# A change to a kernel

A Trainium2 kernel in raw Bass. Each change is traced through the code before it is run; then its result is given, and at the end why.

## The inputs

From the reference program:

~~~python
D_MODEL = 1024
BATCH = 1
SEQ = 2048
DEPTH = 2
GRID_W = 64
CTX_LEN = 256
HEAD_DIM = 64
N_Q_HEADS = 12
N_KV_HEADS = 4
Q_PER_KV = N_Q_HEADS // N_KV_HEADS
ATTN_W = N_Q_HEADS * HEAD_DIM
KV_W = N_KV_HEADS * HEAD_DIM
ROPE_THETA = 10000.0
ROPE_PAIRS = HEAD_DIM // 4
Q_BLOCK = 128
N_FGROUPS = 4
FGROUP_W = 64
FNET_W = N_FGROUPS * FGROUP_W
EVEN_MIX_W = ATTN_W + FNET_W
EVEN_IN_W = 2 * ATTN_W + 2 * KV_W + 2 * FNET_W
EVEN_SPLITS = [ATTN_W, 2 * ATTN_W, 2 * ATTN_W + KV_W, 2 * ATTN_W + 2 * KV_W, 2 * ATTN_W + 2 * KV_W + FNET_W]
MLSTM_HEADS = 4
MLSTM_HEAD_DIM = 256
MLSTM_W = MLSTM_HEADS * MLSTM_HEAD_DIM
CHUNK = 128
N_GATES = 4 * MLSTM_HEADS
ODD_IN_W = 5 * MLSTM_W + N_GATES
ODD_SPLITS = [MLSTM_W, 2 * MLSTM_W, 3 * MLSTM_W, 4 * MLSTM_W, 5 * MLSTM_W]
N_EVEN = (DEPTH + 1) // 2
N_ODD = DEPTH // 2
ALPHA = (2.0 * DEPTH) ** 0.25
BETA = (8.0 * DEPTH) ** -0.25
EPS = 1e-6
kernel_name = 'hybrid_gqa_fnet_mlstm_prefix_dit'
_drawn_inputs = setup_inputs
def setup_inputs(seed: int = 0) -> dict:
    key = jax.random.key(seed)
    ks = jax.random.split(key, 17)
    nrm = lambda k, shape, std: jax.random.normal(k, shape, jnp.float32) * std
    lin = jnp.linspace(3.0, 6.0, MLSTM_HEADS, dtype=jnp.float32)
    zer = jnp.zeros((MLSTM_HEADS,), jnp.float32)
    gate_base = jnp.concatenate([zer, lin, zer, lin])
    return {
        'x': nrm(ks[0], (BATCH, SEQ, D_MODEL), 1.0),
        'c': nrm(ks[1], (BATCH, D_MODEL), 1.0),
        'ctx': nrm(ks[2], (BATCH, CTX_LEN, D_MODEL), 1.0),
        'c_ctx': nrm(ks[3], (D_MODEL,), 1.0),
        'ada_w': nrm(ks[4], (DEPTH, D_MODEL, 3 * D_MODEL), 0.5 * D_MODEL ** -0.5),
        'ada_b': nrm(ks[5], (DEPTH, 3 * D_MODEL), 0.02),
        'post_ln_gain': 1.0 + nrm(ks[6], (DEPTH, D_MODEL), 0.02),
        'post_ln_bias': nrm(ks[7], (DEPTH, D_MODEL), 0.02),
        'even_w_in': nrm(ks[8], (N_EVEN, D_MODEL, EVEN_IN_W), D_MODEL ** -0.5),
        'even_q_gain': 1.0 + nrm(ks[9], (N_EVEN, HEAD_DIM), 0.02),
        'even_k_gain': 1.0 + nrm(ks[10], (N_EVEN, HEAD_DIM), 0.02),
        'even_f_gain': 1.0 + nrm(ks[11], (N_EVEN, N_FGROUPS, FGROUP_W), 0.02),
        'even_w_fmix': nrm(ks[12], (N_EVEN, N_FGROUPS, FGROUP_W, FGROUP_W), FGROUP_W ** -0.5),
        'even_w_out': nrm(ks[13], (N_EVEN, EVEN_MIX_W, D_MODEL), BETA * EVEN_MIX_W ** -0.5),
        'odd_w_in': nrm(ks[14], (N_ODD, D_MODEL, ODD_IN_W), D_MODEL ** -0.5),
        'odd_gate_bias': gate_base + nrm(ks[15], (N_ODD, N_GATES), 0.1),
        'odd_w_out': nrm(ks[16], (N_ODD, MLSTM_W, D_MODEL), BETA * MLSTM_W ** -0.5),
    }
def setup_inputs(seed=0):
    import zlib
    import numpy as np
    out = dict(_drawn_inputs(seed))
    spreads = {}
    factors = {'even_q_gain': 8.0, 'even_k_gain': 8.0, 'even_f_gain': 21.807}
    for name, (base, spread) in spreads.items():
        noise = np.random.default_rng([zlib.crc32(name.encode()), seed]).standard_normal(out[name].shape)
        drawn = base * np.exp(spread * noise) if base else spread * noise
        out[name] = __import__('jax').numpy.asarray(drawn.astype(out[name].dtype))
    for name, factor in factors.items():
        out[name] = (out[name] * factor).astype(out[name].dtype)
    return out
~~~

## The kernel

This version passes the check below. Parts that the changes do not touch are left out, as marked.

~~~python
from contextlib import ExitStack
import numpy as np
import concourse.bass as bass
from concourse import mybir
F32 = mybir.dt.float32
F32R = mybir.dt.float32r
ALU = mybir.AluOpType
ACT = mybir.ActivationFunctionType
AX = mybir.AxisListType
P = 128
D = 1024
KD = D // P
SEQ, CTX = 2048, 256
T = SEQ + CTX
NT = T // P
CT = CTX // P
LT = SEQ // P
GRID_W = 64
HD = 64
NQ, NKV = 12, 4
QPK = NQ // NKV
QW, KVW, FW = NQ * HD, NKV * HD, 256
MH, MD = 4, 256
W0_COLS = 2560
W1_COLS = 5 * D
CH = 512
# ... lines 27 to 31 left out
VW = HD
class Memory:
    def __init__(self, nc):
        self.nc, self.stack, self.all, self.sems = nc, ExitStack(), ExitStack(), []
    def sb(self, name, shape, dt=F32):
        return self.stack.enter_context(self.nc.sbuf_tensor(name, shape, dt))
    def ps(self, name, shape=(P, 512)):
        return self.stack.enter_context(self.nc.psum_tensor(name, list(shape), F32))
    def sem(self, name, count=None):
        new = [self.nc.alloc_semaphore(name if count is None else f"{name}{i}") for i in range(count or 1)]
        self.sems += new
        return new[0] if count is None else new
# ... lines 44 to 46 left out
    def end(self):
        self.stack.close()
        self.stack = ExitStack()
        if self.sems:
            self.nc.all_engine_barrier()
            self.nc.clear_and_free_semaphores(self.sems)
            self.nc.all_engine_barrier()
            self.sems = []
class Steps:
    def __init__(self, eng, sem, base=0):
        self.eng, self.sem, self.base, self.n = eng, sem, base, 0
# ... lines 58 to 68 left out
        self.wbuf, self.bias = m.sb(tag + "w", [P, nbuf, KD // 2, CH]), m.sb(tag + "bias", [1, 2, CH])
        self.rows, self.grow = m.sb(tag + "rows", [P, CH]), m.sb(tag + "grow", [2, CH])
# ... lines 71 to 74 left out
        self.row_out, self.stored, self.done = m.sem(tag + "row_out"), m.sem(tag + "stored"), m.sem(tag + "done")
# ... lines 76 to 117 left out
    def store(self, act, n):
        l, c = self.chunks[n]
        if self.turns[n]:
            return
        r = n - sum(self.turns[:n])
        act.wait_ge(self.row_mm, r + 1)
        act.wait_ge(self.stored, 16 * r)
        self.nc.scalar.activation(self.grow[:], self.prow[0:2, :], ACT.Copy).then_inc(self.row_out, 1)
        act.wait_ge(self.row_out, r + 1)
        act.dma_start(self.s["gates"][l, :, (c - 4) * CH:(c - 3) * CH], self.grow[:]).then_inc(self.stored, 16)
# ... lines 128 to 135 left out
    def all_stored(self, act):
        act.wait_ge(self.stored, 16 * (len(self.chunks) - sum(self.turns)))
# ... lines 138 to 192 left out
        self.gain_ld, self.ld, self.stored = m.sem("hq_gain_ld"), m.sem("hq_ld", 3), m.sem("hq_stored")
        self.const, self.table_done, self.sq_done, self.ss_done = (m.sem("hq_" + n) for n in ("const", "table", "sq", "ss"))
        self.eps_done, self.rs_done, self.px_done, self.turn_done = (m.sem("hq_" + n) for n in ("eps_d", "rs_d", "px_d", "turn_d"))
# ... lines 196 to 200 left out
    def load(self, sp, t):
        if t >= 3:
            sp.wait_ge(self.sq_done, t - 2)
            sp.wait_ge(self.px_done, t - 2)
            sp.wait_ge(self.table_done, t - 2)
        sp.dma_start(self.x[:, t % 3, 0:QW], self.s["proj0"][t * P:(t + 1) * P, 0:QW]).then_inc(self.ld[t % 3], 16)
        sp.dma_start(self.rope[:, t % 3], self.a["rope"][t * P:(t + 1) * P]).then_inc(self.ld[t % 3], 16)
    def loaded(self, eng, t):
        eng.wait_ge(self.ld[t % 3], 32 * (t // 3) + 32)
    def store(self, sp, t):
        sp.wait_ge(self.hi_done, t + 1)
        sp.wait_ge(self.lo_done, t + 1)
        pairs = self.s["q"].rearrange("(i e) (w d) n -> e w d i n", e=2, w=2)
        for e in range(2):
            for w, part in enumerate((self.hi, self.lo)):
                sp.dma_start(pairs[e, w, :, :, t * P:(t + 1) * P],
                             part[e * HD:(e + 1) * HD].rearrange("p b i n -> p (b i) n").bitcast(F32)).then_inc(self.stored, 16)
# ... lines 218 to 228 left out
    def constants(self, dve):
        self.nc.vector.memset(self.eps[:], HD * EPS).then_inc(self.const, 1)
        self.nc.vector.memset(self.power[:], -0.5).then_inc(self.const, 1)
# ... lines 232 to 249 left out
    def sums(self, dve, t):
        dve.wait_ge(self.sq_done, t + 1)
        if t >= 2:
            dve.wait_ge(self.rs_done, t - 1)
        self.nc.vector.tensor_reduce(self.ss[:, t % 2].rearrange("p (s h) -> p s h", s=3), self.sq, AX.X, ALU.add).then_inc(self.ss_done, 1)
# ... lines 255 to 264 left out
        V, px, turn = self.nc.vector, self.px, self.turn
# ... lines 266 to 284 left out
class GateRows:
    def __init__(self, nc, m, s, cols, dec, room, tp, hf):
        self.nc, self.s, self.cols, self.dec, self.tp, self.hf = nc, s, cols, dec, tp, hf
# ... lines 288 to 307 left out
        self.end = (slice(P - 1, P), slice(0, 1))
# ... lines 309 to 314 left out
    def load(self, sp):
        for d in range(2):
            for kind, row in enumerate((8 + 4 * d, 4 * d)):
                for g in range(4):
                    src = self.s["graw"][32 * g + row:32 * g + row + MH, :].rearrange("h (c n) -> (h c) n", n=P)
                    sp.dma_start(self.parts[d][kind][:, g, :], src).then_inc(self.ld, 16)
# ... lines 321 to 372 left out
    def scans(self, dve):
        V, do = self.nc.vector, self.do
        for d in range(2):
            dve.wait_ge(self.f_sum[d], 2)
            dve.wait_ge(self.i_sum[d], 2)
            step = 1 if d == 0 else -1
# ... lines 379 to 388 left out
        V, do, FW, BW = self.nc.vector, self.do, self.FW, self.BW
# ... lines 390 to 407 left out
        V = self.nc.vector
# ... lines 409 to 424 left out
        for sem in self.hf:
# ... lines 426 to 432 left out
    def columns(self, dve):
        V, do, cols = self.nc.vector, self.do, self.cols
# ... lines 435 to 440 left out
def projections(nc, m, a, s, keep, layer, cols=None, dec=None):
# ... lines 442 to 444 left out
    NCH = (W0_COLS, W1_COLS)[layer] // CH
    GATED = (3, 6)[layer]
    NAR = CH if L0 else CH // 2
    steps = [(c, t) for c in range(NCH) for t in range(0 if L0 or c < 4 else CT, NT)]
# ... lines 449 to 451 left out
    K, RING, NST, NACC, PIECES, NX = len(steps), 3 if L0 else 4, 3, 3, 2, 3
# ... lines 453 to 487 left out
    out_done, out_act, stored, warm_done = m.sem(tag + "out"), m.sem(tag + "out_act"), m.sem(tag + "stored", NST), m.sem(tag + "warm_d")
# ... lines 489 to 504 left out
    with nc.Block() as block:
        @block.sync
        def _(sp):
# ... lines 508 to 515 left out
            for k, (c, t) in enumerate(steps):
# ... lines 517 to 525 left out
                if turned_q[k]:
                    row, token = c * CH - C1_Q + (k - pair_of[k]) * 2 * P, (steps[pair_of[k]][1] - CT) * P
# ... lines 528 to 691 left out
        def _(dve):
# ... lines 693 to 721 left out
            def out_of_psum(k):
# ... lines 723 to 728 left out
                st = stage[:, k % NST, :]
# ... lines 730 to 836 left out
class SecondProjection:
# ... lines 838 to 842 left out
    def __init__(self, nc, m, a, s):
        self.nc, self.a, self.s, self.stack, self.rows = nc, a, s, ExitStack(), ExitStack()
# ... lines 845 to 917 left out
    def w_add(self, eng, p, i, parts=range(4)):
# ... lines 919 to 938 left out
        if p is not None and i in self.SUMS:
# ... lines 940 to 953 left out
    def constants(self, pool):
        self.nc.gpsimd.memset(self.half[:], -0.5).then_inc(self.ready, 1)
        self.nc.gpsimd.memset(self.eps[:], EPS).then_inc(self.ready, 1)
# ... lines 957 to 965 left out
        V, p, x = self.nc.vector, i % 2, self.x[:, i % 2, :]
# ... lines 967 to 977 left out
def queries_and_sums(nc, m, a, s, keep, w):
    tag, NX, RING, NH, NACC, NST = "pa_", 2, 4, 4, 3, 3
    TOK, PAIRS, LAT = w.tokens, w.pairs, w.latent
# ... lines 981 to 984 left out
    sums = m.sb(tag + "sums", [P, 2, 4, P])
# ... lines 986 to 991 left out
    hi_done, lo_done, mm_done, out_done, stored = m.sem(tag + "hi"), m.sem(tag + "lo"), m.sem(tag + "mm"), m.sem(tag + "out"), m.sem(tag + "stored", NST)
# ... lines 993 to 1006 left out
    with nc.Block() as block:
        @block.sync
        def _(sp):
# ... lines 1010 to 1012 left out
            def rows(pair):
# ... lines 1014 to 1025 left out
            def query_out(k):
                pair, step = divmod(k, 4)
                sp.wait_ge(out_done, k + 1)
                row, token = step * 2 * P, (TOK[2 * pair] - CT) * P
# ... lines 1030 to 1186 left out
        def _(pe):
# ... lines 1188 to 1205 left out
            def query_step(k):
                pair, step = divmod(k, 4)
# ... lines 1208 to 1236 left out
def seven_products(nc, m, s, keep, w, cols, dec):
# ... lines 1238 to 1255 left out
    stored = m.sem(tag + "stored", 4)
# ... lines 1257 to 1269 left out
    with nc.Block() as block:
        @block.sync
        def _(sp):
            def store(kind, u):
                p, pair = UNITS[u]
                t = w.tokens[2 * pair] + kind // 2
                width = CH // 2 if gated[u] else CH
                at = w.COLUMNS[p] + kind % 2 * width
                finished(sp, kind, u)
                sp.dma_start(s["proj1"][t * P:(t + 1) * P, at:at + width], out[:, kind, 0:width]).then_inc(stored[kind], 16)
# ... lines 1280 to 1305 left out
        def _(act):
            def load(g):
                u, i = divmod(g, 7)
                if g >= NSTG:
                    act.wait_ge(lo_done, g - NSTG + 1)
                act.dma_start(stg[:, g % NSTG].rearrange("p k n -> p (k n)"), s["hsum"][UNITS[u][1], w.ROWS[i]]).then_inc(ld[g % NSTG], 16)
# ... lines 1312 to 1369 left out
        def _(pool):
# ... lines 1371 to 1373 left out
            def gate(kind, u):
# ... lines 1375 to 1377 left out
                G.tensor_tensor(o[:, Z], o[:, Z], f[:, Z], ALU.mult).then_inc(z_done[kind], 1)
                pool.wait_ge(z_done[kind], n + 1)
                G.tensor_tensor(o[:, O], o[:, Z], f[:, O], ALU.mult).then_inc(gate_done[kind], 1)
# ... lines 1381 to 1467 left out
        def _(pe):
            for j in range(N):
                u, i = divmod(j, 7)
                p = UNITS[u][0]
                if gate_step(j) == 22:
                    gr.turned(pe, keep["ident"])
# ... lines 1474 to 1483 left out
def second_projection(nc, m, a, s, keep, cols, dec, w):
    w.weights(m)
    outer, m.stack = m.stack, ExitStack()
    queries_and_sums(nc, m, a, s, keep, w)
    m.free()
    w.rows.close()
    seven_products(nc, m, s, keep, w, cols, dec)
    m.free()
    m.stack = outer
    m.end()
# ... lines 1494 to 1497 left out
def over_turns(eng, count, before, body, after=None):
# ... lines 1499 to 1506 left out
    if after:
        after()
def tile(fn, count, n, p, v, step):
    q = (p + step) % 2
# ... lines 1511 to 1516 stand in the diff
    WIDE = C_GATE - QW
    V_AT, U_AT = C_V - QW, C_U - QW
    raw = m.sb("hd_raw", [P, NR_RAW, WIDE])
    rope = m.sb("hd_rope", [P, NR_RAW, 2, 32])
    table = m.sb("hd_table", [P, 2, 2, HD])
    sq = m.sb("hd_sq", [P, NS, HD])
    ss, rs = m.sb("hd_ss", [P, 2, NS]), m.sb("hd_rs", [P, 2, NS])
    eps, half = m.sb("hd_eps", [P, NS]), m.sb("hd_half", [P, NS])
    px = m.sb("hd_px", [P, 2, NKV, HD])
    turn = m.sb("hd_turn", [P, NKV, HD])
# ... lines 1527 to 1543 stand in the diff
            def load(n):
                sp.dma_start(raw[:, n % NR_RAW, :], s["proj0"][n * P:(n + 1) * P, QW:C_GATE]).then_inc(ld[n % NR_RAW], 16)
                sp.dma_start(rope[:, n % NR_RAW], a["rope"][n * P:(n + 1) * P]).then_inc(ld[n % NR_RAW], 16)
            load(0)
            sp.dma_start(mod.sel[:], a["mod_sel"]).then_inc(mod.const, 16)
            sp.dma_start(mod.sil[:], s["sil"]).then_inc(mod.const, 16)
            for n in range(NR_RAW):
# ... lines 1551 to 1557 stand in the diff
                    sp.wait_ge(un_done, NU * (n + 1))
                    sp.wait_ge(table_done, n + 1)
# ... lines 1560 to 1571 stand in the diff
                act.wait_ge(ld[n % NR_RAW], 32 * (n // NR_RAW) + 32)
                if n >= 2:
                    act.wait_ge(rs_done, n - 1)
                if n:
                    act.wait_ge(sq_done, n)
                r = raw[:, n % NR_RAW, :]
                nc.scalar.activation(vres[:, n].rearrange("p h d -> p (h d)"), r[:, V_AT:U_AT], ACT.Copy)
                for i in range(NS):
                    at = i * HD if i < NKV else U_AT + (i - NKV) * HD
                    x = nc.scalar.activation(sq[:, i, :], r[:, at:at + HD], ACT.Square, accum_out=ss[:, n % 2, i:i + 1])
                x.then_inc(sq_done, 1)
            def high_part(n):
                act.wait_ge(tk_done, n + 1)
                nc.scalar.activation(kres[:, 0:NKV, n * P:(n + 1) * P], four(tk[n % 2]), ACT.Copy).then_inc(khi_done, 1)
            act.dma_start(gk[:], a["qk_gain"][:, QW:QW + HD].broadcast_to([P, HD])).then_inc(gain_ld, 16)
            act.dma_start(gf[:], a["f_gain"].broadcast_to([P, FW])).then_inc(fgain_ld, 16)
            squares(0)
            for n in range(NT):
                if n + 1 < NT:
                    squares(n + 1)
                if n:
# ... lines 1593 to 1601 stand in the diff
            def tables(n):
                pool.wait_ge(ld[n % NR_RAW], 32 * (n // NR_RAW) + 32)
                if n >= 2:
                    pool.wait_ge(px_done, n - 1)
                nc.gpsimd.tensor_tensor(table[:, n % 2].rearrange("p c (i d) -> p c i d", i=2), rope[:, n % NR_RAW].unsqueeze(2).broadcast_to([P, 2, 2, 32]),
                                        gk[:].rearrange("p (i d) -> p i d", i=2).unsqueeze(1).broadcast_to([P, 2, 2, 32]), ALU.mult).then_inc(table_done, 1)
            def norms(n):
# ... lines 1609 to 1612 left out
                    pool.wait_ge(un_done, NU * (n - 1))
                nc.gpsimd.tensor_tensor(rs[:, p], ss[:, p], eps[:], ALU.add).then_inc(eps_done, 1)
                pool.wait_ge(eps_done, n + 1)
                nc.gpsimd.tensor_tensor(rs[:, p], rs[:, p], half[:], ALU.pow).then_inc(rs_done, 1)
# ... lines 1617 to 1622 stand in the diff
            norms(0)
            for n in range(NT):
                if n + 1 < NT:
# ... lines 1626 to 1631 stand in the diff
        def _(dve):
# ... lines 1633 to 1641 stand in the diff
                if n:
                    dve.wait_ge(turn_done, 2 * n)
                x = raw[:, n % NR_RAW, 0:KVW].rearrange("p (h d) -> p h d", d=HD)
                V.tensor_tensor(px[:], x.unsqueeze(1).broadcast_to([P, 2, NKV, HD]),
                                table[:, p].unsqueeze(2).broadcast_to([P, 2, NKV, HD]), ALU.mult).then_inc(px_done, 1)
# ... lines 1647 to 1652 left out
            def scaled(n):
                p = n % 2
                dve.wait_ge(turn_done, 2 * n + 2)
                dve.wait_ge(rs_done, n + 1)
                if n >= 2:
                    dve.wait_ge(tk_done, n - 1)
                V.tensor_tensor(rot[:, p], turn[:].unsqueeze(2).broadcast_to([P, NKV, 2, HD]),
                                rs[:, p, 0:NKV].unsqueeze(2).unsqueeze(3).broadcast_to([P, NKV, 2, HD]), ALU.mult).then_inc(rot_done, 1)
            def normal(n):
# ... lines 1662 to 1664 left out
                for i in range(NU):
                    V.scalar_tensor_tensor(un[:, p, i * HD:(i + 1) * HD], raw[:, n % NR_RAW, U_AT + i * HD:U_AT + (i + 1) * HD],
                                           rs[:, p, NKV + i:NKV + i + 1], gf[:, i * HD:(i + 1) * HD], ALU.mult, ALU.mult).then_inc(un_done, 1)
            def low_part(n):
                dve.wait_ge(khi_done, n + 1)
                V.tensor_tensor(kres[0:HD, NKV:2 * NKV, n * P:(n + 1) * P], four(tk[n % 2])[0:HD],
                                kres[0:HD, 0:NKV, n * P:(n + 1) * P].bitcast(F32), ALU.subtract).then_inc(klo_done, 1)
            dve.wait_ge(gain_ld, 16)
            V.tensor_scalar(gk[:], gk[:], float(HD) ** 0.5, None, ALU.mult).then_inc(g_done, 1)
# ... lines 1674 to 1676 left out
            V.tensor_scalar(gf[:], gf[:], float(HD) ** 0.5, None, ALU.mult).then_inc(gf_done, 1)
            dve.wait_ge(gf_done, 1)
            for n in range(NT):
                if n:
                    products(n)
                    turned(n)
                scaled(n)
# ... lines 1684 to 1690 stand in the diff
            for n in range(NT):
                p = n % 2
                pe.wait_ge(rot_done, n + 1)
                if n >= 2:
                    pe.wait_ge(klo_done, n - 1)
                    pe.wait_ge(khi_done, n - 1)
# ... lines 1697 to 1708 stand in the diff
    LAT = NP > 1
    TOTAL = NKV * NB
    RING, QB = 6, 2 if LAT else TOTAL
    U = 3 if LAT else 1
# ... lines 1713 to 1719 left out
    qa, qb = m.sb(tag + "qa", [P, QB, W], F32R), m.sb(tag + "qb", [P, QB, W], F32R)
    qx = m.sb(tag + "qx", [P, QB, W], F32R) if LAT else qa
    e = m.sb(tag + "e", [P, RING, 2, W])
    mx = m.sb(tag + "mx", [P, NX])
    negm = m.sb(tag + "negm", [P, QB, nq], F32R)
    acc_d, acc_p = m.sb(tag + "acc_d", [P, 2, W]), m.sb(tag + "acc_p", [P, 2, W])
    asum, ot = m.sb(tag + "asum", [P, 2, W]), m.sb(tag + "ot", [P, 2, W])
    rden = m.sb(tag + "rden", [P, nq])
    NO = 2 if LAT else TOTAL
    o = m.sb(tag + "o", [P, NO, nq, HD])
    fold, ones = m.sb(tag + "fold", [P, P]), m.sb(tag + "ones", [P, 1])
    st = [m.ps(tag + f"st{i}", (P, 2, 512)) for i in range(2)]
    slots = [m.ps(tag + f"sx{i}") for i in range(3)]
    acc = m.ps(tag + "acc")
    fo = slots[2]
    NSX = 3 if LAT else 2
    assert not LAT or (NX + 1) % NSX == 0 and NX % NSX == 2
    fold_ld, ones_done, zero_done = m.sem(tag + "fold_ld"), m.sem(tag + "ones"), m.sem(tag + "zero")
    x_ld, q_ld, row_ld = (m.sem(tag + x, QB) for x in ("x_ld", "q_ld", "row_ld"))
    sx_mm, sx_max, negm_done = m.sem(tag + "sx_mm"), m.sem(tag + "sx_max"), m.sem(tag + "negm")
    st_mm, e_done, pv_mm = m.sem(tag + "st_mm"), m.sem(tag + "e"), m.sem(tag + "pv_mm")
    add_d, add_p, comb_done, asum_done = (m.sem(tag + x) for x in ("add_d", "add_p", "comb", "asum"))
    ot_done, fold_mm, rden_done, o_done = (m.sem(tag + x) for x in ("ot", "fold_mm", "rden", "o"))
    stored = m.sem(tag + "stored", 2)
    fixed = lambda n: isinstance(n, int)
    def over_blocks(eng, body):
# ... lines 1746 to 1749 left out
        V = NB // 2
        for g in range(NKV):
# ... lines 1752 to 1760 left out
    use = lambda n, v: (v if LAT else 0)
    pair = lambda p, j: (NP * p + j) % RING
    prev_p = lambda p, back: (p - back) % 2 if LAT else p - back
    with nc.Block() as block:
        @block.sync
        def _(sp):
            sp.dma_start(fold[:], a["fold"]).then_inc(fold_ld, 16)
            def load_x(n, p):
                h = n // nb
                cols = bass.ds((q0 + (n % nb) * nq) * P, W)
                sp.dma_start(qx[:, p, :].bitcast(F32), s["q"][bass.ds(h, 1), :, cols].rearrange("h p n -> p (h n)")).then_inc(x_ld[p], 16)
            def load(n, p):
                h = n // nb
                cols = bass.ds((q0 + (n % nb) * nq) * P, W)
                sp.dma_start(qa[:, p, :].bitcast(F32), s["q"][bass.ds(h, 1), :, cols].rearrange("h p n -> p (h n)")).then_inc(q_ld[p], 16)
                sp.dma_start(qb[0:HD, p, :].bitcast(F32), s["q"][bass.ds(h, 1), 0:HD, cols].rearrange("h p n -> p (h n)")).then_inc(q_ld[p], 16)
            def row(n, p):
                sp.wait_ge(negm_done, n + 1)
                if fixed(n) and n == 0:
                    sp.wait_ge(zero_done, 1)
                for i in range(nq):
                    sp.dma_start(qb[HD:HD + 1, p, i * P:(i + 1) * P].bitcast(F32), negm[:, p, i:i + 1].bitcast(F32)).then_inc(row_ld[p], 16)
            def store(n, p):
                sp.wait_ge(o_done, n + 1)
                h = n // nb
                rows = bass.ds((q0 + (n % nb) * nq) * P, W)
                sp.dma_start(s["attn"][rows, bass.ds(h * HD, HD)].rearrange("(t p) d -> p t d", p=P), o[:, p % NO]).then_inc(stored[p % 2], 16)
            for n in range(QB):
                if LAT:
                    load_x(n, n)
                load(n, n)
            if LAT:
                row(0, 0)
            def body(g, n, p, v, nxt):
                more = LAT and not (fixed(n) and n + 2 >= TOTAL)
                if more:
                    sp.wait_ge(sx_mm, (n + 1) * NX)
                    load_x(n + 2, p)
                if LAT and nxt is not None:
                    row(n + 1, 1 - p)
                if not (fixed(n) and n == 0):
                    store(n - 1, prev_p(p, 1))
                if more:
                    sp.wait_ge(st_mm, (n + 1) * NP)
# ... lines 1805 to 1810 left out
        def _(act):
            def weights(n, p, j):
                k = n * NP + j
                act.wait_ge(st_mm, k + 1)
                if not (fixed(k) and k < RING):
                    act.wait_ge(pv_mm, k - RING + 1)
                    if not LAT:
                        act.wait_ge(asum_done, k - RING + 1)
# ... lines 1819 to 1824 left out
                nc.scalar.activation(e[:, pair(p, j), :, :], st[(NP * p + j) % 2][:, :, 0:W], ACT.Exp).then_inc(e_done, 1)
            def out(n, p):
                act.wait_ge(pv_mm, (n + 1) * NP)
                if not (fixed(n) and n < 2):
                    act.wait_ge(fold_mm, n - 1)
                nc.scalar.activation(ot[:, p % 2, :], acc[:, 0:W], ACT.Copy).then_inc(ot_done, 1)
# ... lines 1831 to 1838 left out
        def _(pool):
            nc.gpsimd.memset(ones[:], 1.0).then_inc(ones_done, 1)
            def sums(n, p):
# ... lines 1842 to 1867 left out
        def _(dve):
# ... lines 1869 to 1875 left out
            def bias(n, p, v):
                dve.wait_ge(sx_max, (n + 1) * NX)
                if not (fixed(n) and n < QB):
                    dve.wait_ge(row_ld[p], v * (16 * nq))
                V.tensor_reduce(negm[:, p, :], mx[:].rearrange("p (s c) -> p s c", s=nq), AX.X, ALU.max, negate=True).then_inc(negm_done, 1)
# ... lines 1881 to 1889 left out
            def norm(n, p, v):
                dve.wait_ge(fold_mm, n + 1)
                V.reciprocal(rden[:], fo[:, 0:nq * (HD + 1)].rearrange("p (s d) -> p s d", s=nq)[:, :, HD]).then_inc(rden_done, 1)
                dve.wait_ge(rden_done, n + 1)
                if LAT and not (fixed(n) and n < 2):
                    dve.wait_ge(stored[p % 2], v * 16)
                V.tensor_tensor(o[:, p % NO], fo[:, 0:nq * (HD + 1)].rearrange("p (s d) -> p s d", s=nq)[:, :, 0:HD],
                                rden[:].unsqueeze(2).broadcast_to([P, nq, HD]), ALU.mult).then_inc(o_done, 1)
# ... lines 1898 to 1930 left out
        def _(pe):
            mm = nc.tensor.matmul
            def high_scores(n, p, v, g, x):
                if x == 0:
                    pe.wait_ge(x_ld[p], (v + 1) * 16) if LAT else pe.wait_ge(q_ld[p], 32)
                if not (fixed(n) and n == 0 and x < NSX):
                    pe.wait_ge(sx_max, n * NX + (min(x - 1, 0) if LAT and x < NSX else x + 1 - NSX))
                if LAT and x == 2 and not (fixed(n) and n < 3):
                    pe.wait_ge(o_done, n - 2)
                lo, width = spans[x % NS]
                i = x // NS
                mm(slots[x % NSX][:, 0:width], qx[:, p, i * P:(i + 1) * P], kres[:, g, lo:lo + width], start=True, stop=True).then_inc(sx_mm, 1)
            def scores(g, n, p, v, j):
# ... lines 1944 to 1950 left out
                for t in range(2):
                    keys = slice((2 * j + t) * P, (2 * j + t + 1) * P)
# ... lines 1953 to 1955 left out
            def values(g, n, p, j):
                pe.wait_ge(e_done, n * NP + j + 1)
                if j == 0 and not (fixed(n) and n == 0):
                    pe.wait_ge(ot_done, n)
                for t in range(2):
                    y = mm(acc[t * HD:(t + 1) * HD, 0:W], vres[:, 2 * j + t, g, :], e[:, pair(p, j), t, :], start=(j == 0), stop=(j == NP - 1))
                y.then_inc(pv_mm, 1)
            def folded(n, p):
# ... lines 1964 to 1969 left out
                for i in range(nq):
                    at, cols = i * (HD + 1), slice(i * P, (i + 1) * P)
# ... lines 1972 to 2018 left out
class OutWeights:
    def __init__(self, nc, m, layer, w, depth):
        tag = f"ow{layer}_"
        self.nc, self.w, self.tag, self.depth = nc, w, tag, depth
        self.whi, self.wlo = m.sb(tag + "whi", [P, KD, D], F32R), m.sb(tag + "wlo", [P, KD, D], F32R)
        self.wst = m.sb(tag + "wst", [P, depth, D])
    def signals(self, m):
        self.ld, self.hi, self.lo = m.sem(self.tag + "ld", self.depth), m.sem(self.tag + "hi"), m.sem(self.tag + "lo")
    def load(self, eng, k):
        if k >= self.depth:
            eng.wait_ge(self.lo, k - self.depth + 1)
        eng.dma_start(self.wst[:, k % self.depth], self.w[k * P:(k + 1) * P, :]).then_inc(self.ld[k % self.depth], 16)
# ... lines 2031 to 2036 left out
def fourier(nc, m, a, s, keep, out_weights):
    jobs = ((0, CT, "dft_ctx"), (CT, LT, "dft_lat"))
    H, Q = LT // 2, LT // 4
# ... lines 2040 to 2050 left out
    pg, py, po = m.ps("fo_pg"), [m.ps(f"fo_py{i}") for i in range(2)], [m.ps(f"fo_po{i}") for i in range(2)]
# ... lines 2052 to 2054 left out
    y_mm, y_out, back_out, o_mm, o_out, stored = m.sem("fo_y_mm"), m.sem("fo_y_out"), m.sem("fo_back_out"), m.sem("fo_o_mm"), m.sem("fo_o_out"), m.sem("fo_stored", NO)
    out_weights.signals(m)
    sums = [(0, 0, H + 1), (0, 1, H + 2)] + [(1, r, r) for r in (0, 8, 4, 2, 6, 1, 3, 5, 7)]
# ... lines 2058 to 2062 left out
    with nc.Block() as block:
        @block.sync
        def _(sp):
# ... lines 2066 to 2073 left out
            for n, (y, flip) in enumerate(outs):
# ... lines 2075 to 2077 left out
                rows = s["four"][0:CTX] if j == 0 else s["four"][CTX:T]
# ... lines 2079 to 2181 left out
        def _(pe):
# ... lines 2183 to 2203 left out
            for y, (j, r, slot) in enumerate(sums):
# ... lines 2205 to 2214 left out
                for h in range(2):
                    cols = slice(h * P, (h + 1) * P)
# ... lines 2217 to 2228 left out
def mixer_out(nc, m, a, s, keep, layer, out, out_weights, following=None):
# ... lines 2230 to 2251 left out
    nrm_done, fin_done, stored, ready, h_sum = m.sem(tag + "nrm"), m.sem(tag + "fin"), m.sem(tag + "stored", 2), m.sem(tag + "ready"), m.sem(tag + "hsum")
    acc_out = m.sem(tag + "acc_out")
    first = lambda n: isinstance(n, int) and n == 0
    with nc.Block() as block:
        @block.sync
        def _(sp):
            def constants():
                for i in range(2 if L0 else 1):
                    sp.dma_start(gate[:, i, :], s["gates"][layer, i:i + 1, :].broadcast_to([P, D])).then_inc(const, 16)
                sp.dma_start(gain[:], a["post_gain"][layer:layer + 1].broadcast_to([P, D])).then_inc(const, 16)
                sp.dma_start(beta[:], a["post_bias"][layer:layer + 1].broadcast_to([P, D])).then_inc(const, 16)
            def inputs(n, p, v):
                sp.wait_ge(y_done[p], v)
                rows = bass.ds((n + t0) * P, P)
# ... lines 2266 to 2305 left out
        def _(pool):
# ... lines 2307 to 2309 left out
            def post(n, p, v):
# ... lines 2311 to 2318 left out
                rows = out[bass.ds(n * P, P), :]
# ... lines 2320 to 2338 left out
        def _(dve):
            K = 3
            def sums(n, p, v):
# ... lines 2342 to 2356 left out
            def norm(n, p, v):
                c = Steps(dve, chain, n * K + 2)
                dve.wait_ge(rstd_done, n + 1)
                c.did(nc.vector.tensor_scalar(r[:], r[:], mv[:, 0:1], rstd[:], ALU.subtract, ALU.mult))
                c.wait()
                dve.wait_ge(stored[p], 16 * v)
                nc.vector.tensor_tensor(fin[:, p, :], r[:], gain[:], ALU.mult).then_inc(nrm_done, 1)
                assert c.n + 2 == K
# ... lines 2365 to 2413 left out
def mlstm(nc, m, a, s, keep, cols, dec, out_weights):
# ... lines 2415 to 2434 left out
    dw_done, sw_done, in_mm, st_mm, up_mm, vw_done = (m.sem("ml_" + x) for x in ("dw_d", "sw_d", "in", "st", "up", "vw_d"))
    inter_done, total_done, den_done, h_done, up_done = (m.sem("ml_" + x) for x in ("inter_d", "total_d", "den_d", "h_d", "up_d"))
    zeroed = m.sem("ml_zeroed")
    stored = [m.sem(f"ml_stored{i}") for i in range(RING)]
# ... lines 2439 to 2444 left out
    before = [sum(fresh[:u]) for u in range(NU + 1)]
    bank = lambda u: 0 if u <= NU // 2 else u % 2
# ... lines 2447 to 2449 left out
    with nc.Block() as block:
        @block.sync
        def _(sp):
            sp.dma_start(mask[:], a["mask"].rearrange("d p n -> p d n")).then_inc(const, 16)
            sp.wait_ge(ready, 2)
            def load(d, p, c, latent):
                rows = slice(c * P, (c + 1) * P)
                sp.dma_start(kb[:, d, p, :], s["proj1"][rows, C1_K:C1_K + D]).then_inc(ld[d][p], 16)
                if latent:
                    tokens = slice((c - CT) * P, (c - CT + 1) * P)
                    sp.dma_start(qt[:, d, p], s["qt"][:, tokens].rearrange("(k p) n -> p k n", p=P)).then_inc(ld[d][p], 16)
                    sp.dma_start(bound[:, d, p], s["mrow"][d * MH:(d + 1) * MH, rows].unsqueeze(0).broadcast_to([P, MH, P])).then_inc(ld[d][p], 16)
                sp.dma_start(vb[:, d, p, :, 0:MD], s["proj1"][rows, C1_V:C1_V + D].rearrange("p (h n) -> p h n", n=MD)).then_inc(ld[d][p], 16)
# ... lines 2463 to 2472 left out
        def _(pool):
# ... lines 2474 to 2484 left out
            def store(g):
                v, p, d = groups[g]
                pool.wait_ge(h_done, (g + 1) * MH)
                rows = chunk(v, p, d) - CT
                pool.dma_start(s["h"][d, rows * P:(rows + 1) * P, :], h[:, g % RING, :]).then_inc(stored[g % RING], 16)
# ... lines 2490 to 2597 left out
        def _(pe):
# ... lines 2599 to 2618 left out
            def scores(u):
                v, p, d, hh, c = units[u]
                if not fresh[u]:
                    return
                pe.wait_ge(tr_out, u + 1)
                if before[u] >= 2:
                    pe.wait_ge(sc_out, before[u] - 1)
                for k in range(2):
                    x = mm(psc[u % 2][:, 0:P], kt[:, u % 3, k, :], qt[:, d, p, 2 * hh + k, :], start=(k == 0), stop=(k == 1))
                x.then_inc(sc_mm, 1)
            def outputs(u):
# ... lines 2630 to 2642 left out
                x.then_inc(st_mm, 1)
# ... lines 2644 to 2646 left out
            for u in range(NU):
                if u + 1 < NU:
                    turned(u + 1)
                scores(u)
# ... lines 2651 to 2655 left out
def laid_out(x, c, ctx, c_ctx, ada_w, ada_b, post_ln_gain, post_ln_bias, even_w_in, even_q_gain, even_k_gain,
# ... lines 2657 to 2659 left out
    a["c_cols"] = np.stack([c[0].reshape(KD, P).T, c_ctx.reshape(KD, P).T], -1)
# ... lines 2661 to 2666 left out
    a["qk_gain"] = np.concatenate([even_q_gain] * NQ + [even_k_gain] * NKV, 1)
# ... lines 2668 to 2681 left out
    for kind, row in ((0, 0), (1, 8), (2, 4), (3, 12)):
        wg[:, row:row + MH] = w[:, 5 * D + kind * MH:5 * D + (kind + 1) * MH]
        gb[row:row + MH, 0] = odd_gate_bias[0, kind * MH:(kind + 1) * MH]
    a["w_gate"], a["gate_bias"] = wg, gb
    return {n: np.ascontiguousarray(np.asarray(v)) for n, v in a.items()}
def tables():
    t = {"ident": np.eye(P)}
    t["mod_sel"] = np.concatenate([np.tile(np.eye(32)[:, 0:2], (4, 1)), np.eye(P)[:, 0:1] * (np.arange(32) < 2)], 1)
    t["fold"] = np.concatenate([np.concatenate([np.eye(HD)] * 2), np.zeros((P, P - HD))], 1)
# ... lines 2691 to 2694 left out
    rope = np.zeros((T, 2, 32))
# ... lines 2696 to 2709 left out
def program(nc, a, out):
    m = Memory(nc)
    dram = lambda name, shape: nc.dram_tensor(name, list(shape), F32, kind="Internal").ap()
    s = {
        "gates": dram("s_gates", (2, 2, D)),
        "sil": dram("s_sil", (P, KD, 32)),
        "proj0": dram("s_proj0", (T, W0_COLS)),
        "un": dram("s_un", (T, FW)),
        "q": dram("s_q", (NQ, P, T)),
        "attn": dram("s_attn", (T, QW)),
        "four": dram("s_four", (T, FW)),
        "x1": dram("s_x1", (T, D)),
        "hsum": dram("s_hsum", (NT // 2, 7, P, CH)),
        "proj1": dram("s_proj1", (T, 4 * D)),
        "qt": dram("s_qt", (D, SEQ)),
        "graw": dram("s_graw", (P, T)),
        "mrow": dram("s_mrow", (2 * MH, T)),
# ... lines 2727 to 2729 left out
    keep = {}
    for name, shape in (("mod", [P, 2, 2, NT, KD]), ("ident", [P, P])):
        keep[name] = m.all.enter_context(nc.sbuf_tensor("keep_" + name, shape, F32))
    modulation(nc, m, a, s, keep)
    projections(nc, m, a, s, keep, 0)
    kres, vres = m.sb("kres", [P, 2 * NKV, T], F32R), m.sb("vres", [P, NT, NKV, VW])
# ... lines 2736 to 2743 stand in the diff
    out_weights = OutWeights(nc, m, 0, a["w_out0"], 2)
    weights_stack, m.stack = m.stack, ExitStack()
    fourier(nc, m, a, s, keep, out_weights)
    m.end()
    second = SecondProjection(nc, m, a, s)
    mixer_out(nc, m, a, s, keep, 0, s["x1"], out_weights, second)
    weights_stack.close()
    cols, dec = m.sb("cols", [P, 2, 4, MH, NT]), m.sb("dec", [P, 2 * MH * NT])
    scan_stack, m.stack = m.stack, ExitStack()
    second_projection(nc, m, a, s, keep, cols, dec, second)
    out_weights = OutWeights(nc, m, 1, a["w_out1"], 1)
    weights_stack, m.stack = m.stack, ExitStack()
    mlstm(nc, m, a, s, keep, cols, dec, out_weights)
    m.end()
    mixer_out(nc, m, a, s, keep, 1, out[0], out_weights)
# ... lines 2759 to 2772 left out
~~~

## The check

Each version is built for the chip and then run in the instruction-level simulator with its race detector on. The run must end, and the outputs must be finite and agree with the reference within bounds. A version can fail by a data race, a semaphore race, a deadlock, NaN or inf, wrong values, a read of memory that it has not written, or a refusal by the build. The simulator fills memory that was never written with NaN and refuses most reads of bytes that still belong to an earlier tile. The race detector takes semaphore waits and drains, with what follows from them, as order. Queue order serves between TensorE's matmuls and transposes, except in the row-tile case below; on another engine it does not order a compute instruction's write after an earlier compute instruction's read, whatever the distance. It also counts as data races, when nothing orders them, two engines on one PSUM bank and 32-partition quadrant, reads included; two matmuls from different row tiles of one tiling mode into one bank and quadrant; and two Pool instructions in which different Q7 cores both read or both write the same 16 partitions, the cores being counted from each operand's start partition. A wait on an engine's compute instruction covers its earlier compute instructions. Most reads of SBUF or PSUM bytes last written under another tensor's name are refused, padding included.

## Change 1, to the kernel above

~~~diff
--- before.py
+++ after.py
@@ -1511,6 +1511,102 @@
     w = v + (p + step - q) // 2
     if not isinstance(n, int) or 0 <= n + step < count:
         fn(n + step, q, w)
+class ContextAttention:
+    def __init__(self, nc, m, a, s, kres, vres):
+        self.nc, self.a, self.s, self.kres, self.vres = nc, a, s, kres, vres
+        self.W = W = CT * P
+        self.qa, self.qb = m.sb("ca_qa", [P, NQ, W], F32R), m.sb("ca_qb", [P, NQ, W], F32R)
+        self.negm = m.sb("ca_negm", [P, NQ, CT], F32R)
+        self.e, self.asum, self.ot = m.sb("ca_e", [P, 2, CT, W]), m.sb("ca_asum", [P, 2, W]), m.sb("ca_ot", [P, 2, W])
+        self.rden, self.o = m.sb("ca_rden", [P, 2, CT]), m.sb("ca_o", [P, NQ, CT, HD])
+        self.fold, self.ones = m.sb("ca_fold", [P, P]), m.sb("ca_ones", [P, 1])
+        self.sx, self.st, self.res = m.ps("ca_sx", (P, CT, W)), m.ps("ca_st", (P, CT, W)), m.ps("ca_res")
+        self.fo = self.res[:, W:W + CT * (HD + 1)].rearrange("p (s d) -> p s d", s=CT)
+        self.q_ld, self.fold_ld, self.row_ld, self.stored = m.sem("ca_q_ld", NKV), m.sem("ca_fold_ld"), m.sem("ca_row_ld", NQ), m.sem("ca_stored")
+        self.fixed, self.sx_mm, self.negm_done, self.st_mm, self.e_done = (m.sem("ca_" + x) for x in ("fixed", "sx_mm", "negm", "st_mm", "e"))
+        self.pv_mm, self.asum_done, self.ot_done, self.fold_mm = (m.sem("ca_" + x) for x in ("pv_mm", "asum", "ot", "fold_mm"))
+        self.rden_done, self.o_done = m.sem("ca_rden"), m.sem("ca_o_done")
+    def load(self, sp, g):
+        mine = slice(QPK * g, QPK * (g + 1))
+        if g == 0:
+            sp.dma_start(self.fold[:], self.a["fold"]).then_inc(self.fold_ld, 16)
+        sp.dma_start(self.qa[:, mine, :].bitcast(F32), self.s["q"][mine, :, 0:self.W].rearrange("h p n -> p h n")).then_inc(self.q_ld[g], 16)
+        sp.dma_start(self.qb[0:HD, mine, :].bitcast(F32), self.s["q"][mine, 0:HD, 0:self.W].rearrange("h p n -> p h n")).then_inc(self.q_ld[g], 16)
+    def constants(self, dve):
+        self.nc.vector.memset(self.qb[HD:P].bitcast(F32), 0.0).then_inc(self.fixed, 1)
+        self.nc.vector.memset(self.ones[:], 1.0).then_inc(self.fixed, 1)
+    def high_scores(self, pe, n):
+        pe.wait_ge(self.q_ld[n // QPK], 32)
+        if n:
+            pe.wait_ge(self.negm_done, n)
+        for i in range(CT):
+            x = self.nc.tensor.matmul(self.sx[:, i, :], self.qa[:, n, i * P:(i + 1) * P], self.kres[:, n // QPK, 0:self.W], start=True, stop=True)
+        x.then_inc(self.sx_mm, 1)
+    def bias(self, dve, n):
+        dve.wait_ge(self.sx_mm, n + 1)
+        self.nc.vector.tensor_reduce(self.negm[:, n, :], self.sx[:], AX.X, ALU.max, negate=True).then_inc(self.negm_done, 1)
+    def row(self, pool, n):
+        pool.wait_ge(self.negm_done, n + 1)
+        if n == 0:
+            pool.wait_ge(self.fixed, 1)
+        for i in range(CT):
+            pool.dma_start(self.qb[HD:HD + 1, n, i * P:(i + 1) * P].bitcast(F32), self.negm[:, n, i:i + 1].bitcast(F32)).then_inc(self.row_ld[n], 16)
+    def scores(self, pe, n):
+        g = n // QPK
+        pe.wait_ge(self.row_ld[n], 16 * CT)
+        if n:
+            pe.wait_ge(self.e_done, n)
+        for t in range(CT):
+            keys = slice(t * P, (t + 1) * P)
+            self.nc.tensor.matmul(self.st[:, t, :], self.kres[:, g, keys], self.qa[:, n, :], start=True, stop=False)
+            x = self.nc.tensor.matmul(self.st[:, t, :], self.kres[:, NKV + g, keys], self.qb[:, n, :], start=False, stop=True)
+        x.then_inc(self.st_mm, 1)
+    def exponentials(self, act, n):
+        act.wait_ge(self.st_mm, n + 1)
+        if n >= 2:
+            act.wait_ge(self.pv_mm, n - 1)
+            act.wait_ge(self.asum_done, n - 1)
+        self.nc.scalar.activation(self.e[:, n % 2], self.st[:], ACT.Exp).then_inc(self.e_done, 1)
+    def values(self, pe, n):
+        pe.wait_ge(self.e_done, n + 1)
+        if n:
+            pe.wait_ge(self.ot_done, n)
+        for t in range(CT):
+            x = self.nc.tensor.matmul(self.res[t * HD:(t + 1) * HD, 0:self.W], self.vres[:, t, n // QPK, :], self.e[:, n % 2, t, :], start=True, stop=True)
+        x.then_inc(self.pv_mm, 1)
+    def sums(self, dve, n):
+        dve.wait_ge(self.e_done, n + 1)
+        if n >= 2:
+            dve.wait_ge(self.fold_mm, n - 1)
+        self.nc.vector.tensor_tensor(self.asum[:, n % 2, :], self.e[:, n % 2, 0, :], self.e[:, n % 2, 1, :], ALU.add).then_inc(self.asum_done, 1)
+    def out(self, act, n):
+        act.wait_ge(self.pv_mm, n + 1)
+        if n >= 2:
+            act.wait_ge(self.fold_mm, n - 1)
+        self.nc.scalar.activation(self.ot[:, n % 2, :], self.res[:, 0:self.W], ACT.Copy).then_inc(self.ot_done, 1)
+    def folded(self, pe, n):
+        if n == 0:
+            pe.wait_ge(self.fold_ld, 16)
+            pe.wait_ge(self.fixed, 2)
+        else:
+            pe.wait_ge(self.o_done, n)
+        pe.wait_ge(self.ot_done, n + 1)
+        pe.wait_ge(self.asum_done, n + 1)
+        for i in range(CT):
+            cols = slice(i * P, (i + 1) * P)
+            self.nc.tensor.matmul(self.fo[:, i, 0:HD], self.ot[:, n % 2, cols], self.fold[:, 0:HD], start=True, stop=True)
+            x = self.nc.tensor.matmul(self.fo[:, i, HD:HD + 1], self.asum[:, n % 2, cols], self.ones[:], start=True, stop=True)
+        x.then_inc(self.fold_mm, 1)
+    def norm(self, dve, n):
+        dve.wait_ge(self.fold_mm, n + 1)
+        self.nc.vector.reciprocal(self.rden[:, n % 2, :], self.fo[:, :, HD]).then_inc(self.rden_done, 1)
+        dve.wait_ge(self.rden_done, n + 1)
+        self.nc.vector.tensor_tensor(self.o[:, n], self.fo[:, :, 0:HD], self.rden[:, n % 2, :].unsqueeze(2).broadcast_to([P, CT, HD]), ALU.mult).then_inc(self.o_done, 1)
+    def store(self, pool, n):
+        pool.wait_ge(self.o_done, n + 1)
+        pool.dma_start(self.s["attn"][0:self.W, n * HD:(n + 1) * HD].rearrange("(t p) d -> p t d", p=P), self.o[:, n]).then_inc(self.stored, 16)
+    def all_stored(self, pool):
+        pool.wait_ge(self.stored, 16 * NQ)
 def heads(nc, m, a, s, keep, kres, vres):
     NU, NR_RAW = FW // HD, 4
     NS = NKV + NU
@@ -1527,17 +1623,22 @@
     rot = m.sb("hd_rot", [P, 2, NKV, 2, HD])
     un = m.sb("hd_un", [P, 2, FW])
     gk, gf = m.sb("hd_gk", [P, HD]), m.sb("hd_gf", [P, FW])
-    rows = m.sb("hd_rows", [P, T // 2], F32R)
     tk = [m.ps(f"hd_tk{i}") for i in range(2)]
     gain_ld, fgain_ld, ld = m.sem("hd_gain_ld"), m.sem("hd_fgain_ld"), m.sem("hd_ld", NR_RAW)
     fixed_done, g_done, gf_done, table_done = (m.sem("hd_" + x) for x in ("fixed", "g", "gf", "table_done"))
     sq_done, eps_done, rs_done = (m.sem("hd_" + x) for x in ("sq_done", "eps_done", "rs_done"))
     px_done, turn_done, rot_done, un_done = (m.sem("hd_" + x) for x in ("px_done", "turn_done", "rot_done", "un_done"))
-    tk_done, khi_done, klo_done, rows_done, row_ld = (m.sem("hd_" + x) for x in ("tk_done", "khi_done", "klo_done", "rows_done", "row_ld"))
+    tk_done, khi_done, klo_done, rows_done, rows_zero = (m.sem("hd_" + x) for x in ("tk_done", "khi_done", "klo_done", "rows_done", "rows_zero"))
     un_stored = m.sem("hd_un_stored", 2)
     mod = Modulation(nc, m, "hm_", a, s, [(0, 4), (0, 5)] + [(1, c) for c in range(6)], 4, 1)
     PIECES = len(mod.pieces)
     four = lambda t: t[:].rearrange("p (h n) -> p h n", n=P)
+    ca = ContextAttention(nc, m, a, s, kres, vres)
+    END = NQ + 7
+    def blocks(eng, n, *steps):
+        for step, lag in steps:
+            if 0 <= n - lag < NQ:
+                step(eng, n - lag)
     with nc.Block() as block:
         @block.sync
         def _(sp):
@@ -1551,7 +1652,10 @@
                 if n:
                     load(n)
                 mod.load(sp, n)
+            ca.load(sp, 0)
             for n in range(NT):
+                if 0 < n < NKV:
+                    ca.load(sp, n)
                 if n + NR_RAW < NT:
                     sp.wait_ge(sq_done, n + 1)
                     sp.wait_ge(px_done, n + 1)
@@ -1560,12 +1664,6 @@
                     load(n + NR_RAW)
                 if n + NR_RAW < PIECES:
                     mod.load(sp, n + NR_RAW)
-                if n == 4:
-                    sp.wait_ge(rows_done, 2)
-                    for h in range(NKV):
-                        for i in range(2):
-                            sp.dma_start(kres[HD:P, NKV + h, i * (T // 2):(i + 1) * (T // 2)].bitcast(F32), rows[0:HD].bitcast(F32)).then_inc(row_ld, 16)
-            sp.wait_ge(row_ld, 32 * NKV)
         @block.scalar
         def _(act):
             def squares(n):
@@ -1593,9 +1691,12 @@
                     high_part(n - 1)
                 if n >= 2 and n % 2 == 0:
                     mod.collect(act, n // 2 - 1)
+                blocks(act, n, (ca.exponentials, 5), (ca.out, 6))
                 if n >= 3 and n % 2:
                     mod.store(act, n // 2 - 1)
             high_part(NT - 1)
+            for n in range(NT, END):
+                blocks(act, n, (ca.exponentials, 5), (ca.out, 6))
             mod.all_stored(act)
         @block.gpsimd
         def _(pool):
@@ -1617,6 +1718,13 @@
             def store_un(n):
                 pool.wait_ge(un_done, NU * (n + 1))
                 pool.dma_start(s["un"][n * P:(n + 1) * P, :], un[:, n % 2, :]).then_inc(un_stored[n % 2], 16)
+            def bias_rows(h, i):
+                x = kres[:, NKV + h, i * (T // 2):(i + 1) * (T // 2)].bitcast(F32)
+                if h or i:
+                    pool.wait_ge(rows_done, 2 * h + i)
+                nc.gpsimd.memset(x[HD:P], 0.0).then_inc(rows_zero, 1)
+                pool.wait_ge(rows_zero, 2 * h + i + 1)
+                nc.gpsimd.memset(x[HD:HD + 1], 1.0).then_inc(rows_done, 1)
             pool.wait_ge(fixed_done, 2)
             pool.wait_ge(g_done, 1)
             tables(0)
@@ -1626,6 +1734,16 @@
                     tables(n + 1)
                     norms(n + 1)
                 store_un(n)
+                if n < NKV:
+                    pool.wait_ge(table_done, n + 2)
+                    pool.wait_ge(rs_done, n + 2)
+                    for i in range(2):
+                        bias_rows(n, i)
+                    pool.wait_ge(rows_done, 2 * n + 2)
+                blocks(pool, n, (ca.row, 3), (ca.store, 8))
+            for n in range(NT, END + 1):
+                blocks(pool, n, (ca.row, 3), (ca.store, 8))
+            ca.all_stored(pool)
             for p in range(2):
                 pool.wait_ge(un_stored[p], 16 * (NT // 2))
         @block.vector
@@ -1633,9 +1751,7 @@
             V = nc.vector
             V.memset(eps[:], HD * EPS).then_inc(fixed_done, 1)
             V.memset(half[:], -0.5).then_inc(fixed_done, 1)
-            V.memset(rows[:].bitcast(F32), 0.0).then_inc(rows_done, 1)
-            dve.wait_ge(rows_done, 1)
-            V.memset(rows[0:1].bitcast(F32), 1.0).then_inc(rows_done, 1)
+            ca.constants(dve)
             def products(n):
                 p = n % 2
                 dve.wait_ge(table_done, n + 1)
@@ -1684,7 +1800,10 @@
                 normal(n)
                 if n:
                     low_part(n - 1)
+                blocks(dve, n, (ca.bias, 3), (ca.sums, 6), (ca.norm, 7))
             low_part(NT - 1)
+            for n in range(NT, END):
+                blocks(dve, n, (ca.bias, 3), (ca.sums, 6), (ca.norm, 7))
             mod.spread(dve, keep, 1)
         @block.tensor
         def _(pe):
@@ -1697,12 +1816,17 @@
                 for i in range(NKV):
                     tr = nc.tensor.transpose(four(tk[p])[:, i, :], rot[:, p, i].rearrange("p e d -> p (e d)"), keep["ident"][:])
                 tr.then_inc(tk_done, 1)
+                if n == 5:
+                    pe.wait_ge(rows_done, 2 * NKV)
+                blocks(pe, n, (ca.high_scores, 3), (ca.scores, 5), (ca.values, 6), (ca.folded, 7))
                 if n == 0:
                     pe.wait_ge(mod.const, 32)
                 if n < PIECES:
                     mod.products(pe, n)
                 if n >= 2 and n % 2 == 0:
                     mod.fold(pe, n // 2 - 1)
+            for n in range(NT, END):
+                blocks(pe, n, (ca.high_scores, 3), (ca.scores, 5), (ca.values, 6), (ca.folded, 7))
 def attention(nc, m, a, s, keep, kres, vres, tag, q0, nq, nb, nk):
     W = nq * P
     NP, NB = nk // 2, QPK * nb
@@ -2736,8 +2860,6 @@
     attention_stack, m.stack = m.stack, ExitStack()
     heads(nc, m, a, s, keep, kres, vres)
     m.end()
-    attention(nc, m, a, s, keep, kres, vres, "ac_", 0, CT, 1, CT)
-    m.end()
     attention(nc, m, a, s, keep, kres, vres, "al_", CT, 4, LT // 4, NT)
     m.end()
     attention_stack.close()
~~~

### Trace

1. Hunks in order.
 - New class `ContextAttention`: SBUF `qa`, `qb`, `negm`, `e`, `asum`, `ot`, `rden`, `o`, `fold`, `ones`. PSUM `ca_sx`, `ca_st` and `ca_res`, the last with a view `fo` inside it. 29 semaphores.
 - `heads` declarations: `rows` and `row_ld` go; `rows_zero`, `ca`, `END = 19` and `blocks` come.
 - Sync: `ca.load` is added; the row DMAs and the `row_ld` wait are removed.
 - Scalar: exponentials at lag 5, out at lag 6, tail 18.
 - Pool: `bias_rows` memsets into `kres`, row at lag 3, store at lag 8, final waits.
 - Vector: `ca.constants` replaces the `rows` memsets; bias lag 3, sums lag 6, norm lag 7.
 - Tensor: `rows_done` wait at n == 5, then high_scores 3, scores 5, values 6, folded 7.
 - `program`: the `ac_` attention call is removed.

2. Space. In bytes per partition, `ca` adds 12288 + 12288 + 96 + 4096 + 2048 + 2048 + 16 + 6144 + 512 + 4, about 39.5 KB, and 4608 go with `rows`. `kres` 73728, `vres` 18432, the printed heads buffers about 27 KB, and Modulation with its printed 32768 + 4096 + 2048 + 2048 bring the total near 204000. The Trainium skill's SBUF page gives about 208 KiB usable, 212992 bytes. The rest of Modulation's buffers is left out, so the exact total cannot be formed; the printed part fits. In PSUM, two `tk` and three `ca` banks make five, leaving three for Modulation, whose allocations are left out.

3. Bias rows. Does anything lose its ones and zeros? `bias_rows(h, i)` clears partitions 64..127 of half i of plane 4+h, waits `rows_zero >= 2h+i+1`, then sets partition 64 to 1.0. For h=3, i=1 the counts are 8 and 8. The low part writes partitions 0..63 only, so there is no overlap. PE reads these rows first in scores(0) at n=5, after `pe.wait_ge(rows_done, 2 * NKV)` = 8, which Pool reaches at its n=3. The removed `row_ld` wait is replaced by this.

4. Key readiness. high_scores(0) on PE at n=3 reads `kres[:, 0, 0:256]`, the columns of tiles 0 and 1. The same PE iteration has already waited `klo_done >= 2` and `khi_done >= 2`, which covers both tiles, high and low. `vres` tiles 0 and 1 are written by ACT in squares(0) and squares(1), ahead of exponentials(0) on that engine, and values waits on `e_done`. That closes through an ACT completion.

5. Query operands. `qa` and `qb[0:64]` come under `q_ld[g] >= 32`, two DMAs of 16 on one semaphore, waited for in full. `qb[64:128]` is zeroed by DVE, and row(0) waits `fixed >= 1` before the DMA into partition 64. scores(n) waits `row_ld[n] >= 32`, again two DMAs in full, and those Pool DMAs follow the zeroing. Every row of the contraction is written.

6. Could the new steps deadlock? At n=3 DVE does scaled(3), then bias(0), which needs PE high_scores(0). PE at n=3 needs `rot_done 4`, already issued by scaled(3). Pool at n=3 finishes its memsets, then row(0) needs `negm_done 1`. PE at n=5 needs `row_ld[0]`. ACT at n=5 needs `st_mm 1` from that PE iteration. At n=6, values(0) waits `e_done 1` from ACT n=5, and out(0) follows it. At n=7, folded(0) needs `ot_done 1` and `asum_done 1`, both from n=6, and norm(0) needs `fold_mm 1`. Tail n=18: out(11) was issued at n=17, folded(11) and norm(11) run, and Pool's n=19 stores block 11. No cycle is visible; Modulation's hidden waits are not judged.

7. `sx` and `st`. high_scores(n) waits `negm_done n`, so the DVE read of block n-1 is over before PE writes again. scores(n) waits `e_done n`, so the ACT read of n-1 is over. Each bank has one reader and is handed back and forth, so both close.

8. `res`. Its shape is the default (P, 512), 2 KiB: one bank. Columns 0..255 take the values output, and `fo` is columns 256..385 of the same bank. Three engines use it: PE writes (values, folded), ACT reads (out), DVE reads (norm). The Trainium skill's PSUM page says any two engines on one bank and quadrant collide even at disjoint columns, reads against reads included. Is each pair ordered?

9. Pair PE values / DVE norm. At iteration m+1 PE begins with `pe.wait_ge(rot_done, m+2)`, produced by scaled(m+1), which sits after blocks(m) on DVE. So for m+1 < 18, values(m-5) starts after norm(m-7) is finished. That pair closes in the main loop. In the tail the rot wait is absent. At n=18 no values step exists (18-6=12), but at n=17 it still runs inside the loop, so the pair is never exposed.

10. Pair PE folded / ACT out. Take m=7. PE issues values(1), which waits `e_done 2` and `ot_done 1` and increments `pv_mm` to 2. Next comes folded(0): `fold_ld 16`, `fixed 2`, `ot_done >= 1`, `asum_done >= 1`. `ot_done >= 1` is out(0), not out(1). ACT runs out(1) once `act.wait_ge(self.pv_mm, 2)` passes; its `fold_mm` wait applies only from n=2. So out(1) reads `res[:, 0:256]` while folded(0) writes `fo`. Both cover all 128 partitions (the stationary operand has 128 columns). Is there an indirect edge? Before out(1), ACT ran exponentials(2), which waits `st_mm 3`, `pv_mm 1` and `asum_done 1`; all these precede folded(0) on PE. Nothing on PE after values(1) is known to ACT, and nothing in folded(0) depends on out(1). The pair is unordered.

11. Middle trip, m=10: values(4), then folded(3) waiting `o_done 3`, `ot_done 4` (out(3)), `asum_done 4`. out(4) waits `pv_mm 5` and `fold_mm 3`, which is folded(2). The same gap recurs in every block up to m=17 with folded(10) and out(11). Since PE moves directly from values to folded while ACT is released by values, the two also tend to coincide in time.

12. Pair DVE norm / ACT out. norm(0) waits `fold_mm 1`, and folded(0) knows only out(0). out(1) has no wait on `o_done`. These are two engines reading one bank with no order, a second conflict of the same kind.

13. Remaining places. `ot` and `asum` reuse is covered by `fold_mm >= n-1`; `e` reuse by `pv_mm` and `asum_done` at n-1. `o` has twelve slots, so none is reused. `fo` data is protected by `o_done`; only the bank sharing is not. Clearing accumulate bits does no harm there, since every `res` matmul is single-shot with start=True.

14. Weighing: the arithmetic and hand-offs look sound, and space appears to suffice as far as it is printed. The unordered use of the `ca_res` bank, first at iteration 7 between folded(0) and out(1), does not depend on the schedule. The forecast is a data race reported on that PSUM bank.

Verdict before the run: it fails with a data race (chance of passing: 5 in 100).

### Result

The version failed with a data race.

~~~text
PsumBankConflict: PSUM bank conflict (core 0): Activation READ(ca_res) and the earlier PE WRITE(ca_res) both use PSUM bank 7, partitions 0-31, and nothing orders them: the earlier instruction is PE instruction #2564 and engine Activation is only synchronized with PE instructions through #2560.
Prior Instruction I-6878 :  PE Matmult out=[dt.float32@ca_res_set+385:[[512, 128], [1, 1]]] in=[dt.float32@ca_ones_set:[[1, 128], [1, 1]], dt.float32@ca_asum_set+128:[[512, 128], [1, 128]]] start_tensor_calc=True stop_tensor_calc=True tile_size=(128, 128) tile_position=(0, 0)  update:S[ca_fold_mm]++1
Current Instruction I-5744 : ACT Activation wait:S[ca_pv_mm]>=2 out=[dt.float32@ca_ot_set+256:[[512, 128], [1, 256]]] in=[dt.float32@ca_res_set:[[512, 128], [1, 256]], 0, 1, 0] func=ActivationFunctionType.Copy  update:S[ca_ot]++1
~~~

## Trying a fix

Step 10 found it: the earlier PE instruction #2564 is the `ones` matmul of folded(0), and the ACT read is out(1), released by `ca_pv_mm` >= 2. Bank 7 is the last, so a spare is unlikely; `folded` must wait for the out of block n+1.

~~~diff
--- before.py
+++ after.py
@@ -1591,5 +1591,5 @@
         else:
             pe.wait_ge(self.o_done, n)
-        pe.wait_ge(self.ot_done, n + 1)
+        pe.wait_ge(self.ot_done, min(n + 2, NQ))
         pe.wait_ge(self.asum_done, n + 1)
         for i in range(CT):
~~~

Folded(n) now follows out(n+1), so norm(n) does too; values(n+2) waits for `rot_done` behind norm(n), which orders out(n+2) after both. The cap serves block 11. The new risk is a deadlock: PE now waits for ACT of the same iteration. The scores and values it needs are issued earlier on PE, but `mod.collect` stands before out and is left out; likely it needs only earlier products. Most weight lies on passing. Chance of passing: 85 in 100.

The patched version passed the check.

The run confirms that `min(n + 2, NQ)` removes the reported race without a deadlock; the patched version was not run on a chip. It cures the fault: norm(n) follows folded(n), hence out(n+1), which also closes step 12's pair. It gives up any overlap of folded(n) with out(n+1). That `mod.collect` needs only earlier products, and that no bank is spare, were guesses at left-out lines.

## Why change 1 failed

The deciding rule, stated in the check and on the Trainium skill's PSUM page, is per bank and 32-partition quadrant, not per column. Before the change, the attention call kept `acc` apart from `fo = slots[2]`. The same page measures such overlaps raising a hardware error, with the colliding reader mostly getting wrong data, so out(1) could read wrong values on a chip whenever the two coincide (not run).

The trace in hindsight. The forecast was right, for the right cause. Step 10 decided it. Step 12's second conflict, norm(0) on DVE against out(1) on ACT, also stands in the failing version's code, though no message shows it.

Step 2's "near 204000" is loose: the items it lists, 73728 + 18432 + 39540 + 27072 + 40960, make 199732, or 202548 with the `keep` tensors. The 27072 takes `WIDE` as 768, inferred because `C_GATE` is left out. The conclusion is unchanged. Steps 2 and 6 leaned on left-out Modulation lines; the failure came from the race detector, so the build did not refuse the version.

To carry over. When two results of one pipeline share a PSUM bank and 32-partition quadrant, even at disjoint columns, list every pair of engines that touches that bank and quadrant and find the wait that orders each pair across neighbouring blocks, not only the waits that protect the data.
